# A change to a kernel

A Trainium2 kernel in raw Bass. Each change is traced through the code before it is run; then its result is given, and at the end why.

## The inputs

From the reference program:

~~~python
D_MODEL = 1024
BATCH = 1
SEQ = 1024
DEPTH = 1
DEC_BATCH = 1
DEC_SEQ = 64
PAST_LEN = 512
CHUNK = 64
CONV_W = 4
D_RNN = 1024
RG_BLOCKS = 8
RG_BW = D_RNN // RG_BLOCKS
RG_C = 8.0
D_ML = 2 * D_MODEL
H_ML = 8
DH_IN = D_ML // H_ML
DK = 128
DV = 256
D_FF = 4 * D_MODEL
EPS = 1e-6
IN_SIZES = (D_RNN, D_RNN, D_ML, D_ML, H_ML, H_ML, D_MODEL, D_MODEL)
D_IN_TOTAL = 2 * D_RNN + 2 * D_ML + 2 * H_ML + 2 * D_MODEL
kernel_name = 'hawk_mlstm_parallel_streaming_step'
~~~

The reference program's inputs, by name, type and shape:

~~~text
x_prompt: float32 [1, 1024, 1024]
x_sample: float32 [1, 64, 1024]
state_rglru_conv: float32 [1, 1, 3, 1024]
state_rglru_h: float32 [1, 1, 1024]
state_mlstm_conv: float32 [1, 1, 3, 2048]
state_mlstm_C: float32 [1, 1, 8, 256, 128]
state_mlstm_n: float32 [1, 1, 8, 128]
state_mlstm_m: float32 [1, 1, 8]
norm_mix: float32 [1, 1024]
w_in: float32 [1, 1024, 8208]
b_if: float32 [1, 16]
conv_rglru_w: float32 [1, 4, 1024]
conv_rglru_b: float32 [1, 1024]
rglru_wa: float32 [1, 8, 128, 128]
rglru_ba: float32 [1, 1024]
rglru_wx: float32 [1, 8, 128, 128]
rglru_bx: float32 [1, 1024]
rglru_lambda: float32 [1, 1024]
conv_mlstm_w: float32 [1, 4, 2048]
conv_mlstm_b: float32 [1, 2048]
mlstm_wq: float32 [1, 8, 256, 128]
mlstm_wk: float32 [1, 8, 256, 128]
mlstm_wv: float32 [1, 8, 256, 256]
w_branch_a: float32 [1, 1024, 1024]
w_branch_b: float32 [1, 2048, 1024]
w_out: float32 [1, 1024, 1024]
norm_mlp: float32 [1, 1024]
w_mlp_up: float32 [1, 1024, 4096]
w_mlp_down: float32 [1, 4096, 1024]
norm_final: float32 [1024]
~~~

## The kernel

This version passes the check below. Parts that the changes do not touch are left out, as marked.

~~~python
from contextlib import ExitStack
import numpy as np
import concourse.bass as bass
from concourse import mybir
F32 = mybir.dt.float32
F32R = mybir.dt.float32r
ACT = mybir.ActivationFunctionType
ALU = mybir.AluOpType
P = 128
D_MODEL = 1024
SEQ = 1024
DEC_SEQ = 64
CONV_W = 4
TAIL = CONV_W - 1
HEADS = 8
DK = 128
DV = 256
D_RNN = 1024
D_ML = HEADS * DV
D_FF = 4 * D_MODEL
EPS = 1e-6
RG_C = 8.0
KB = D_MODEL // P
GAP = 4
SAMPLE0 = SEQ + GAP
CARRY = SAMPLE0 - 1
COLS = SAMPLE0 + DEC_SEQ
TILES = 3
TW = COLS // TILES
BANK = 512
CH = 128
NCH = SEQ // CH + 1
KEY0 = [CH * c for c in range(NCH - 1)] + [COLS - CH]
COL0 = [CH * c for c in range(NCH - 1)] + [SAMPLE0]
VW = DV + 1
CLEN = [CH] * (NCH - 1) + [DEC_SEQ]
CHUNK = 512
W_RG = 0
W_GATES = W_RG + 5 * KB
W_AO = W_GATES + 2
W_X0 = W_AO + 4 * KB
W_HEAD = W_X0 + 4
PER_HEAD = 14
W_GB = W_HEAD + PER_HEAD * HEADS - 4
W_OUT = W_GB + 2 * KB
W_MLP = W_OUT + 2 * KB
GROUPS = D_FF // D_MODEL
W_END = W_MLP + 32 * GROUPS
A_RG, B_RG = 1, 1
A_G = A_RG + 2 * KB
B_G = B_RG + 2 * KB
A_AO, B_AO = A_G + 1, B_G
A_X0, B_X0 = A_AO + KB, B_AO + KB
A_HD, B_HD = A_X0 + 1, B_X0 + 1
A_GB, B_GB = A_HD + 8 * HEADS - 1, B_HD + 8 * HEADS - 1
A_WO, B_WO = A_GB + 4, B_GB + 4
A_ML, B_ML = A_WO + 4, B_WO + 4
A_N2 = A_ML + 4
A_N3 = A_ML + 8 * GROUPS + 1
S_ID = 0
S_MASK = 128
S_MASK8 = 256
S_RG = 320
S_ML = S_RG + 8 * 13
S_GAIN = S_ML + 16 * 8
S_N0 = S_GAIN + 24
S_BIF = S_N0 + 8
S_M0 = S_BIF + 1
S_COLS = S_M0 + 1
XC, R, I, TH, G, SQ, H, GG = range(8)
IG, LF, EM, FF, MASK, MM, AR, EE = range(8)
ROWS_DVE, ROWS_ACT = 18, 7
FREE = 1
GELU_C = 0.044715
GELU_K = 0.7978845608028654
def build(nc, x_t, small_d, rowmask_d, w_d, c0_d, rows_d, mixa_d, y_d, conv_d, hlast_d, c_d, n_d, m_d):
    outer = ExitStack()
    sb_in = lambda st, name, shape, dt=F32: st.enter_context(nc.sbuf_tensor(name, shape, dt))
    sb = lambda name, shape, dt=F32: sb_in(outer, name, shape, dt)
    sem = lambda name: outer.enter_context(nc.semaphore(name))
    ps = outer.enter_context(nc.psum_tensor("ps", [P, 8, BANK], F32))
    slot_a, slot_b = ps[:, 0:3, 0:TW], ps[:, 3:6, 0:TW]
    slots = [slot_a, slot_b]
    u_hi = sb("u_hi", [P, KB, COLS], F32R)
    u_lo = sb("u_lo", [P, KB, COLS], F32R)
    acc = sb("acc", [P, KB, COLS])
    w_raw = sb("w_raw", [P, 2, CHUNK])
    w_hi = sb("w_hi", [P, 2, CHUNK], F32R)
    w_lo = sb("w_lo", [P, 2, CHUNK], F32R)
    small = sb("small", [P, S_COLS])
    ones = sb("ones", [P, P])
    eps_c = sb("eps_c", [P, 1])
    warm = sb("warm", [P, 1])
    rstd = sb("rstd", [P, COLS])
    cso = sb("cso", [P, 24, 6])
    hso = sb("hso", [P, KB, 2])
    nso = sb("nso", [P, HEADS, 2])
    mso = sb("mso", [HEADS, 2])
    with ExitStack() as st:
        p0 = sb_in(st, "p0", [P, 4, COLS])
    with ExitStack() as st:
        ya_hi = sb_in(st, "ya_hi", [P, KB, COLS], F32R)
        ya_lo = sb_in(st, "ya_lo", [P, KB, COLS], F32R)
        rpre = sb_in(st, "rpre", [P, COLS + TAIL])
        rx_hi = sb_in(st, "rx_hi", [P, COLS], F32R)
        rx_lo = sb_in(st, "rx_lo", [P, COLS], F32R)
        c8 = sb_in(st, "c8", [P, 8, KB])
        rp = sb_in(st, "rp", [P, 13])
        rc8 = sb_in(st, "rc8", [P, 1])
        rcol = sb_in(st, "rcol", [P, NCH])
    with ExitStack() as st:
        yb_hi = sb_in(st, "yb_hi", [P, 2, COLS], F32R)
        yb_lo = sb_in(st, "yb_lo", [P, 2, COLS], F32R)
        xm_hi = sb_in(st, "xm_hi", [P, 2, COLS], F32R)
        xm_lo = sb_in(st, "xm_lo", [P, 2, COLS], F32R)
        preq = sb_in(st, "preq", [P, COLS + TAIL])
        vt = sb_in(st, "vt", [P, NCH * VW])
        bc = sb_in(st, "bc", [P, 3, COLS])
        cst = sb_in(st, "cst", [P, 2, VW])
        csm = sb_in(st, "csm", [P, VW])
        kt = sb_in(st, "kt", [P, 2, P])
        sw = sb_in(st, "sw", [P, 2, P])
        zw = sb_in(st, "zw", [P, 2, P])
        bp = sb_in(st, "bp", [P, 2, 8])
        ecol = sb_in(st, "ecol", [P, 2, NCH, HEADS])
        hcol = sb_in(st, "hcol", [P, 2, NCH])
# ... lines 127 to 136 left out
    vt3 = vt[:].rearrange("p (c v) -> p c v", v=VW)
    conv1, conv2 = vt[:, 0:COLS], vt[:, COLS:2 * COLS]
    s_small, s_rowmask, s_raw0, s_raw1 = sem("small_in"), sem("rowmask_in"), sem("raw0_in"), sem("raw1_in")
    s_raw = [s_raw0, s_raw1]
    s_x = [sem(f"x_in{j}") for j in range(KB)]
    s_whi, s_wlo = sem("chunk_hi"), sem("chunk_split")
    s_chunk = sem("chunk_multiplied")
    s_drA, s_drB = sem("slot_a_drained"), sem("slot_b_drained")
    s_dr = [s_drA, s_drB]
    s_va, s_k_mm, s_r_mm, s_bb = sem("v_first_mm"), sem("k_mm"), sem("r_mm"), sem("branch_b_even_mm")
    s_out = sem("stored")
    s_const, s_const_dve = sem("constants_set"), sem("pads_zeroed")
    r_cs, r_hs, m_cs2, m_dec = sem("rg_tails"), sem("rg_h_out"), sem("ml_tails"), sem("ml_decays")
    s_sq, s_ssum, s_norm, s_std, s_rstd, s_nhi, s_nlo = [sem(n) for n in (
        "squared", "squares_summed", "norm_mm", "std", "rstd", "normed_hi", "normed_lo")]
    n_diag, n_bc, n_out = sem("rstd_diagonals"), sem("rstd_broadcast_mm"), sem("rstd_out")
    s_sp, s_spv = sem("softplus_act"), sem("softplus_dve")
    (r_pre, r_tap0, r_g, r_xhi, r_sq, r_th, r_tg, r_a, r_gain, r_yhi) = [sem("rg_" + n) for n in (
        "pre", "tap0", "g", "x_hi", "sq", "th", "tg", "a", "gain", "y_hi")]
    (r_rp, r_pad, r_conv, r_xlo, r_inner, r_ix, r_a2, r_p, r_b, r_fix, r_scan, r_gg, r_y, r_ylo) = [
        sem("rg_" + n) for n in ("params", "pads", "conv", "x_lo", "inner", "ix", "a2", "p", "b", "carry",
                                 "scan", "gg", "y", "y_lo")]
    w_pre, w_act, w_dve, w_tr, w_col, w_colz, w_st = [sem("rows_" + n) for n in (
        "pre", "act", "dve", "transposed", "cols", "cols_zeroed", "stored")]
    ao_sig, ao_st = sem("ga_sigmoid"), sem("mix_a_stored")
    (m_xhi, m_tap0, m_sig, m_chi, m_v, m_e, m_kt, m_zs, m_yhi) = [sem("ml_" + n) for n in (
        "x_hi", "tap0", "sig", "c_hi", "v", "e", "kt", "zs", "y_hi")]
    (m_bp, m_pad, m_xlo, m_conv, m_silu, m_clo, m_hcol, m_mask, m_qw, m_sw, m_c, m_rec, m_hn, m_y, m_ylo,
     m_cs, m_no) = [sem("ml_" + n) for n in (
         "params", "pads", "x_lo", "conv", "silu", "c_lo", "head_cols", "masked", "qw", "scores_w", "state", "rec",
         "h", "y", "y_lo", "sample_n", "n_out")]
    m_s_mm, m_u_mm, m_o_mm = sem("scores_mm"), sem("state_mm"), sem("h_mm")
    m_one, m_z, m_oe = sem("ml_v_ones"), sem("ml_z"), sem("ml_o_out")
# ... lines 170 to 181 left out
    def as3(ap):
        return ap.rearrange("p (a b) -> p a b", a=TILES)
    def blk(t, n):
        if isinstance(n, int):
            return t[:, n, :]
        return t[:, bass.ds(n, 1), :].rearrange("p a c -> p (a c)")
    def gain(n):
        return small[:, S_GAIN + n:S_GAIN + n + 1]
    def gain2(n):
        if isinstance(n, int):
            return small[:, S_GAIN + KB + n:S_GAIN + KB + n + 1]
        return small[:, bass.ds(n + S_GAIN + KB, 1)]
    def a_up(g, half):
        return (A_ML if isinstance(g, int) and g == 0 else A_ML + 1, B_ML)[half] + 8 * g
    def loop(eng, n, body):
        with eng.Fori(0, n) as i:
            body(i)
# ... lines 199 to 205 left out
        def more(i):
            for c in range(2):
                src = w_d[bass.ds(sp.snap(2 * i + 2 + c), 1)].rearrange("a p m -> p (a m)")
                sp.wait_ge(s_wlo, 2 * i + c + 1)
                sp.dma_start(w_raw[:, c, :], src).then_inc(s_raw[c], 16)
# ... lines 211 to 226 left out
    def _(pool):
        nc.gpsimd.memset(ones[:], 1.0).then_inc(s_const, 1)
        nc.gpsimd.memset(eps_c[:], EPS).then_inc(s_const, 1)
        one = ones[:, 0:1].broadcast_to([P, CHUNK])
        pool.wait_ge(s_const, 1)
        def split(c, j, first):
            pool.wait_ge(s_raw[c], 16 * j + 16)
            if not first:
                pool.wait_ge(s_chunk, 2 * j + c - 1)
            nc.gpsimd.tensor_tensor(w_hi[:, c, :], w_raw[:, c, :], one, ALU.mult).then_inc(s_whi, 1)
            pool.wait_ge(s_whi, 2 * j + c + 1)
            nc.gpsimd.tensor_tensor(w_lo[:, c, :], w_raw[:, c, :], w_hi[:, c, :].bitcast(F32),
                                    ALU.subtract).then_inc(s_wlo, 1)
        split(0, 0, True)
        split(1, 0, True)
        def both(i):
            split(0, i + 1, False)
            split(1, i + 1, False)
        loop(pool, W_END // 2 - 1, both)
    @block.tensor
    def _(pe):
        def product(slot, blocks, rhs_hi, rhs_lo, before=None, done=None):
            last_k = len(blocks) - 1
            for k, (chunk, ws, off, last) in enumerate(blocks):
                if chunk is not None:
                    pe.wait_ge(s_wlo, chunk + 1)
                if before is not None:
                    before(k)
                hi, lo = w_hi[:, ws, off:off + P], w_lo[:, ws, off:off + P]
                for n, (w, r) in enumerate(((hi, rhs_hi), (hi, rhs_lo), (lo, rhs_hi))):
                    for t in range(TILES):
                        mm = nc.tensor.matmul(slots[slot][:, t, :], w, r(k)[:, t * TW:(t + 1) * TW],
                                              start=(k == 0 and n == 0), stop=(k == last_k and n == 2))
                if last:
                    mm.then_inc(s_chunk, 1)
                elif k == last_k and done is not None:
                    mm.then_inc(done, 1)
        def full(chunk):
            return [(chunk + k // 4 if k % 4 == 0 else None, k // 4, (k % 4) * P, k % 4 == 3) for k in range(KB)]
        def full_odd(chunk):
            return [(c, 1 - ws, off, last) for c, ws, off, last in full(chunk)]
        U = (lambda k: u_hi[:, k, :], lambda k: u_lo[:, k, :])
        def norm_sum(src, wait):
            wait()
            for t in range(TILES):
                mm = nc.tensor.matmul(slot_a[:, t, :], ones[:], src[:, t * TW:(t + 1) * TW], start=True, stop=True)
            mm.then_inc(s_norm, 1)
        def first_norm():
            pe.wait_ge(s_const, 2)
            pe.wait_ge(s_ssum, KB)
            for c in range(NCH):
                mm = nc.tensor.matmul(ps[:, 6, c:c + 1], p0[:, 2, KEY0[c]:KEY0[c] + CH], ones[:, 0:1],
                                      start=True, stop=True)
            mm.then_inc(s_norm, 1)
        def broadcast(t):
            pe.wait_ge(n_diag, 2)
            if t == 2:
                pe.wait_ge(n_out, 1)
            nc.tensor.matmul(ps[:, 6 + t % 2, 0:TW], ones[:], p0[:, 3, t * TW:(t + 1) * TW],
                             start=True, stop=True).then_inc(n_bc, 1)
        def rg(i, first=False):
            for half in range(2):
                start = first and half == 0
                c = W_RG + 10 * i + 5 * half
                pick = full_odd if half else full
                a0, b0 = A_RG + 4 * i + 2 * half, B_RG + 4 * i + 2 * half
                pe.wait_ge(s_drA, a0)
                product(0, pick(c), *U, before=(lambda k: pe.wait_ge(s_nlo, k + 1)) if start else None)
                pe.wait_ge(s_drB, b0)
                if start:
                    first_norm()
                product(1, pick(c + 2), *U, before=(lambda k: broadcast(k - 2) if 2 <= k < 5 else None)
                        if start else None)
                x = (lambda k: rx_hi[:], lambda k: rx_lo[:])
                pe.wait_ge(s_drA, a0 + 1)
                pe.wait_ge(r_xlo, 2 * i + half + 1)
                product(0, [(c + 4, half, 0, False)], *x, done=s_r_mm)
                pe.wait_ge(s_drB, b0 + 1)
                product(1, [(None, half, P, True)], *x)
        rg(0, True)
        with pe.Fori(1, KB // 2) as i:
            rg(i)
        pe.wait_ge(s_drA, A_G)
        product(0, full(W_GATES), *U)
        def ao(n):
            pe.wait_ge(s_drB, B_AO + n)
            product(1, full(W_AO + 4 * n), *U)
            pe.wait_ge(s_drA, A_AO + n)
            product(0, full(W_AO + 4 * n + 2), lambda k: ya_hi[:, k, :], lambda k: ya_lo[:, k, :],
                    before=lambda k: pe.wait_ge(r_ylo, k + 1 + FREE))
        loop(pe, KB, ao)
        pe.wait_ge(w_dve, ROWS_DVE)
        pe.wait_ge(w_act, ROWS_ACT)
        for r, row in enumerate((EE, MASK)):
            for c in range(NCH):
                o = (r * NCH + c) * HEADS
                mm = nc.tensor.transpose(ps[:, 6, o:o + HEADS], acc[0:HEADS, row, KEY0[c]:KEY0[c] + CH],
                                         small[0:HEADS, S_ID:S_ID + HEADS])
        mm.then_inc(w_tr, 1)
        def xm(chunk, a, b):
            pe.wait_ge(s_drA, a)
            product(0, full(chunk), *U)
            pe.wait_ge(s_drB, b)
            product(1, full(chunk + 2), *U)
        xm(W_X0, A_X0, B_X0)
        pe.wait_ge(w_colz, 1)
        def head(h, last):
            c0, a0, b0 = W_HEAD + PER_HEAD * h, A_HD + 8 * h, B_HD + 8 * h
            C = (lambda k: xc_hi[:, k, :], lambda k: xc_lo[:, k, :])
            pe.wait_ge(s_drA, a0)
            product(0, [(c0, 0, 0, False), (None, 0, P, False)], *C,
                    before=lambda k: pe.wait_ge(m_clo, 2 * h + k + 1), done=s_k_mm)
            pe.wait_ge(s_drB, b0)
            product(1, [(None, 0, 2 * P, False), (None, 0, 3 * P, True)], *C)
            pe.wait_ge(s_wlo, c0 + 2)
            pe.wait_ge(s_drA, a0 + 1)
            for c in range(NCH):
# ... lines 344 to 352 left out
                if c == 5:
                    mm.then_inc(s_va, 1)
            mm.then_inc(s_chunk, 1)
            def scores(c):
                if c == 0:
                    pe.wait_ge(s_drB, b0 + 1)
                    pe.wait_ge(s_drA, a0 + 2)
                k0, t0, n = KEY0[c], COL0[c], CLEN[c]
                nc.tensor.matmul(ps[:, 6 + c % 2, 0:n], kz[:, k0:k0 + CH], preq[:, t0:t0 + n], start=True, stop=True)
                nc.tensor.transpose(ps[:, 2 + 3 * (c % 2), 0:P], kz[:, k0:k0 + CH],
                                    small[:, S_ID:S_ID + P]).then_inc(m_s_mm, 1)
# ... lines 364 to 407 left out
            Y = (lambda k: yb_hi[:, k, :], lambda k: yb_lo[:, k, :])
            for m in range(KB):
                ws, off = (m // 2) % 2, (m % 2) * 2 * P
                first = c1 + m // 2 if m % 2 == 0 else None
                pe.wait_ge(s_dr[m % 2], (b1 if m % 2 else a1) + m // 2)
                product(m % 2, [(first, ws, off, False), (None, ws, off + P, m % 2 == 1)], *Y,
                        before=lambda k: pe.wait_ge(m_ylo, 2 * h + k + 1), done=s_bb)
        loop(pe, HEADS - 1, lambda h: head(h, False))
        head(HEADS - 1, True)
        def gb(i):
            for half in range(2):
                pe.wait_ge(s_dr[half], (A_GB, B_GB)[half] + i)
                product(half, full(W_GB + 4 * i + 2 * half), *U)
        loop(pe, KB // 2, gb)
        A = (lambda k: act_hi[:, k, :], lambda k: act_lo[:, k, :])
        def wo(i):
            for half in range(2):
                pe.wait_ge(s_dr[half], (A_WO, B_WO)[half] + i)
                product(half, full(W_OUT + 4 * i + 2 * half), *A, before=lambda k: pe.wait_ge(g_lo, k + 1))
        loop(pe, KB // 2, wo)
        def up(g, a):
            def pair(i):
                for half in range(2):
                    pe.wait_ge(s_dr[half], (a, B_ML)[half] + 8 * g + i)
                    product(half, full(W_MLP + 32 * g + 4 * i + 2 * half), *U,
                            before=lambda k: pe.wait_ge(s_nlo, KB + k + 1))
            loop(pe, KB // 2, pair)
        def down(g):
            def pair(i):
                for half in range(2):
                    pe.wait_ge(s_dr[half], (A_ML + 1, B_ML)[half] + 8 * g + 4 + i)
                    product(half, full(W_MLP + 32 * g + 16 + 4 * i + 2 * half), *A,
                            before=lambda k: pe.wait_ge(h_lo, 8 * g + k + 1 + FREE))
            loop(pe, KB // 2, pair)
        def n2():
            pe.wait_ge(s_drA, A_N2)
            pe.wait_ge(o_ssum, KB)
        def group(g):
            up(g, A_ML + 1)
            down(g)
# ... lines 448 to 452 left out
        def n3():
            pe.wait_ge(s_drA, A_N3)
            pe.wait_ge(f_ssum, KB)
        norm_sum(tmp[:, 1, :], n3)
    @block.scalar
    def _(act):
        def a(out, in_, f, inc, **kw):
            nc.scalar.activation(out, in_, f, **kw).then_inc(inc, 1)
        act.sem_inc(s_drA, 1)
        act.sem_inc(s_drB, 1)
        act.sem_inc(ao_st, 16)
        act.sem_inc(m_cout, 16)
        act.wait_ge(s_const, 2)
        act.wait_ge(s_small, 16)
        act.wait_ge(s_spv, 1)
        a(c8[:, 2, :], c8[:, 1, :], ACT.Exp, s_sp, scale=-1.0)
        for j in range(KB):
            act.wait_ge(s_x[j], 16)
            a(u_hi[:, j, :], acc[:, j, :], ACT.Copy, s_nhi, scale=gain(j))
            if j >= 2:
                act.wait_ge(s_ssum, j - 1)
            a(p0[:, j % 2, :], acc[:, j, :], ACT.Square, s_sq)
        def std(n, dst):
            act.wait_ge(s_norm, n + 1)
            nc.scalar.activation(as3(dst), slot_a, ACT.Sqrt, scale=1.0 / D_MODEL, bias=eps_c[:, 0:1])\
                .then_inc(s_drA, 1)
        act.wait_ge(s_norm, 1)
        a(rcol[:], ps[:, 6, 0:NCH], ACT.Sqrt, s_std, scale=1.0 / D_MODEL, bias=eps_c[:, 0:1])
        for t in range(TILES):
            act.wait_ge(n_bc, t + 1)
            a(rstd[:, t * TW:(t + 1) * TW], ps[:, 6 + t % 2, 0:TW], ACT.Copy, n_out)
        def convolve(n):
            act.wait_ge(r_pad, n + 1)
            a(acc[:, XC, :], rpre[:, 0:COLS], ACT.Identity, r_tap0, scale=rp[:, 0:1], bias=rp[:, 4:5])
        def x_hi(n):
            act.wait_ge(r_conv, TAIL * n + TAIL)
            a(rx_hi[:], acc[:, XC, :], ACT.Copy, r_xhi)
        def gates_out(n):
            act.wait_ge(s_r_mm, n + 1)
            nc.scalar.activation(as3(acc[:, R, :]), slot_a, ACT.Sigmoid, bias=rp[:, 5:6]).then_inc(s_drA, 1)
            act.wait_ge(s_chunk, W_RG + 5 * n + 5)
            nc.scalar.activation(as3(acc[:, I, :]), slot_b, ACT.Sigmoid, bias=rp[:, 6:7]).then_inc(s_drB, 1)
        def y_hi(n):
            act.wait_ge(r_y, n + 1)
            a(blk(ya_hi, n), acc[:, GG, :], ACT.Copy, r_yhi)
        def rg(n, last):
            act.wait_ge(s_drB, B_RG + 2 * n + 1)
            a(acc[:, SQ, :], acc[:, G, :], ACT.Square, r_sq)
            act.wait_ge(s_drA, A_RG + 2 * n + 2)
            a(acc[:, TH, :], acc[:, R, :], ACT.Tanh, r_th, scale=rc8[:, 0:1])
            act.wait_ge(r_inner, n + 1)
            a(acc[:, SQ, :], acc[:, SQ, :], ACT.Tanh, r_tg, scale=GELU_C * GELU_K)
            act.wait_ge(r_th, n + 1)
            a(acc[:, R, :], acc[:, R, :], ACT.Exp, r_a, scale=rc8[:, 0:1])
            if not last:
                act.wait_ge(r_ix, n + 1)
                convolve(n + 1)
            act.wait_ge(r_p, n + 1)
            a(acc[:, TH, :], acc[:, TH, :], ACT.Sqrt, r_gain, scale=-1.0)
            if not last:
                x_hi(n + 1)
                nc.scalar.activation(warm[:], eps_c[:], ACT.Sigmoid).then_inc(s_warm, 1)
                act.wait_ge(r_scan, n + 1)
                gates_out(n + 1)
            y_hi(n)
# ... lines 518 to 526 left out
        a(row(IG), row(IG), ACT.Identity, w_act, bias=small[0:HEADS, S_BIF:S_BIF + 1])
        act.wait_ge(s_drA, A_AO)
        a(row(LF), acc[32:32 + HEADS, LF, :], ACT.Identity, w_act, bias=small[32:32 + HEADS, S_BIF:S_BIF + 1])
        def ao(n):
            act.wait_ge(s_drB, B_AO + n + 1)
            a(rpre[:, 0:COLS], rpre[:, 0:COLS], ACT.Sigmoid, ao_sig)
            dst = mixa_d[bass.ds(n, 1)].rearrange("a p c -> p (a c)")
            act.wait_ge(s_drA, A_AO + n + 1)
            act.dma_start(dst, rpre[:, 0:COLS]).then_inc(ao_st, 16)
        act.wait_ge(w_dve, 1)
        a(row(EM), row(EM), ACT.Exp, w_act, scale=-1.0)
        act.wait_ge(w_act, 3)
        a(row(EM), row(EM), ACT.Ln, w_act, bias=ones[0:HEADS, 0:1])
        ao(0)
        act.wait_ge(w_dve, 7)
        a(row(EM), row(MM), ACT.Exp, w_act, scale=-1.0)
# ... lines 543 to 551 left out
        def xm(h):
            for cb in range(2):
                act.wait_ge(m_pad, 4 * h + 2 * cb + 2)
                a(xm_hi[:, cb, :], preq[:, TAIL:], ACT.Copy, m_xhi)
                if cb:
                    act.wait_ge(m_clo, 2 * h + 1)
                a(conv1, preq[:, 0:COLS], ACT.Identity, m_tap0, scale=bp[:, cb, 0:1], bias=bp[:, cb, 4:5])
                act.wait_ge(m_conv, TAIL * (2 * h + cb) + TAIL)
                a(conv2, conv1, ACT.Sigmoid, m_sig)
                act.wait_ge(m_silu, 2 * h + cb + 1)
                a(xc_hi[:, cb, :], conv1, ACT.Copy, m_chi)
        def load_head(h):
            one = bass.ds(h, 1)
            src = rows_d[one].rearrange("a r c -> a (r c)")
            act.dma_start(bc[:, 0:2, :].rearrange("p r c -> p (r c)"),
                          src[:, 0:2 * COLS].broadcast_to([P, 2 * COLS])).then_inc(m_bc, 16)
            act.dma_start(csm[:, 0:DV], c0_d[one].rearrange("a p v -> p (a v)")).then_inc(m_c0, 16)
        act.wait_ge(s_chunk, W_X0 + 2)
        act.wait_ge(w_st, 48)
        act.wait_ge(ao_st, 16 * KB + 16)
# ... lines 572 to 574 left out
        def head(h, last):
# ... lines 576 to 578 left out
            nc.scalar.activation(as3(kz), slot_a, ACT.Copy).then_inc(s_drA, 1)
            act.wait_ge(s_chunk, c0 + 1)
            nc.scalar.activation(as3(preq[:, 0:COLS]), slot_b, ACT.Copy, scale=float(DK) ** -0.5)\
                .then_inc(s_drB, 1)
# ... lines 583 to 589 left out
            nc.scalar.activation(vt3[:, 0:6, 0:DV], half_v(0, 6), ACT.Copy).then_inc(s_drA, 1)
            act.wait_ge(s_chunk, c0 + 2)
            nc.scalar.activation(vt3[:, 6:NCH, 0:DV], half_v(3, NCH - 6), ACT.Copy).then_inc(s_drB, 1)
            def keys(c):
                act.wait_ge(m_s_mm, NCH * h + c + 1)
                if c >= 2:
                    act.wait_ge(m_u_mm, NCH * h + c - 1)
                a(kt[:, c % 2, :], ps[:, 2 + 3 * (c % 2), 0:P], ACT.Copy, m_kt, scale=hcol[:, 1, c:c + 1])
# ... lines 598 to 627 left out
        def load(dram, n, dst, inc):
            act.dma_start(dst, dram[bass.ds(n, 1)].rearrange("a p c -> p (a c)")).then_inc(inc, 16)
        for half in range(2):
            load(mixa_d, half, tmp[:, 2 + half, :], g_in[half])
        def gb(i, last):
            for half in range(2):
                n = 2 * i + half
                act.wait_ge(s_dr[half], (A_GB, B_GB)[half] + i + 1)
                a(tmp[:, half, :], tmp[:, half, :], ACT.Sigmoid, g_sig)
                act.wait_ge(g_mix, n + 1)
                a(blk(act_hi, n), tmp[:, half, :], ACT.Copy, g_hi)
                if not last:
                    load(mixa_d, n + 2, tmp[:, 2 + half, :], g_in[half])
# ... lines 641 to 645 left out
        def wo(i, last):
            for half in range(2):
                n = 2 * i + half
                act.wait_ge(s_dr[half], (A_WO, B_WO)[half] + i + 1)
                a(blk(u_hi, n), blk(acc, n), ACT.Identity, s_nhi, scale=gain2(n))
                a(tmp[:, 2, :], blk(acc, n), ACT.Square, o_sq)
                if not last:
                    load(x_t, n + 2, tmp[:, half, :], o_in[half])
        loop(act, KB // 2 - 1, lambda i: wo(i, False))
        wo(KB // 2 - 1, True)
        def up(g):
            def pair(i):
                for half in range(2):
                    j = 8 * g + 2 * i + half
                    act.wait_ge(s_chunk, W_MLP + 32 * g + 4 * i + 2 * half + 2)
                    act.wait_ge(h_s, j - 1 + 2 * FREE)
                    nc.scalar.activation(as3(tmp[:, half, :]), slots[half], ACT.Relu).then_inc(s_dr[half], 1)
                    act.wait_ge(s_dr[half], a_up(g, half) + i + 1)
                    a(blk(act_hi, 2 * i + half), tmp[:, half, :], ACT.Square, h_hi)
            loop(act, KB // 2, pair)
        up(0)
        act.wait_ge(s_norm, 2)
        nc.scalar.activation(as3(tmp[:, 3, :]), slot_a, ACT.Identity, scale=1.0 / D_MODEL, bias=eps_c[:, 0:1])\
            .then_inc(s_drA, 1)
        with act.Fori(1, GROUPS) as g:
            up(g)
        def final(i):
            for half in range(2):
                n = 2 * i + half
                act.wait_ge(h_acc, KB * (GROUPS - 1) + n + 1 + FREE)
                a(tmp[:, 0, :], blk(acc, n), ACT.Square, f_sq)
        loop(act, KB // 2, final)
        std(2, tmp[:, 3, :])
    @block.vector
    def _(dve):
        V = nc.vector
        def stt(out, in0, scalar, in1, op0, op1, inc):
            V.scalar_tensor_tensor(out, in0, scalar, in1, op0, op1).then_inc(inc, 1)
        def tt(out, in0, in1, op, inc):
            V.tensor_tensor(out, in0, in1, op).then_inc(inc, 1)
# ... lines 686 to 688 left out
        dve.sem_inc(h_acc, FREE)
        V.memset(rpre[:, 0:TAIL], 0.0).then_inc(s_const_dve, 1)
        dve.wait_ge(s_small, 16)
        lam = small[:, S_RG + 7:S_RG + 13 * KB:13]
        c = [c8[:, j, :] for j in range(8)]
        steps = [
            lambda: V.scalar_tensor_tensor(c[1], lam, -1.0, lam, ALU.mult, ALU.max),
            lambda: V.tensor_scalar(c[3], c[2], 2.0, None, ALU.add),
            lambda: V.reciprocal(c[4], c[3]),
            lambda: V.tensor_tensor(c[5], c[2], c[4], ALU.mult),
            lambda: V.tensor_tensor(c[6], c[5], c[5], ALU.mult),
            lambda: V.tensor_scalar(c[7], c[6], 1.0 / 15, None, ALU.mult),
        ] + [
            (lambda k=k: V.scalar_tensor_tensor(c[7], c[7], 1.0 / k, c[6], ALU.add, ALU.mult))
            for k in (13, 11, 9, 7, 5, 3)
        ] + [
            lambda: V.scalar_tensor_tensor(c[3], c[7], 1.0, c[5], ALU.add, ALU.mult),
            lambda: V.tensor_tensor(c[4], c[1], lam, ALU.subtract),
            lambda: V.tensor_scalar(c[4], c[4], -RG_C / 2, None, ALU.mult),
            lambda: V.scalar_tensor_tensor(c[0], c[3], -2 * RG_C, c[4], ALU.mult, ALU.add),
        ]
        steps[0]().then_inc(s_spv, 1)
        def rest(slot, dst, inc):
            tt(as3(dst), slot, as3(rstd[:]), ALU.mult, inc)
        for j in range(KB):
            dve.wait_ge(s_nhi, j + 1)
            stt(u_lo[:, j, :], acc[:, j, :], gain(j), u_hi[:, j, :].bitcast(F32), ALU.mult, ALU.subtract, s_nlo)
            dve.wait_ge(s_sq, j + 1)
            if j == 0:
                V.tensor_copy(p0[:, 2, :], p0[:, 0, :]).then_inc(s_ssum, 1)
            else:
                dve.wait_ge(s_ssum, j)
                tt(p0[:, 2, :], p0[:, 2, :], p0[:, j % 2, :], ALU.add, s_ssum)
        dve.wait_ge(s_std, 1)
        V.reciprocal(rcol[:], rcol[:]).then_inc(s_rstd, 1)
        dve.wait_ge(s_rstd, 1)
        ident = small[:, S_ID:S_ID + P]
        full_w, rest_w = NCH - 1, COLS - SEQ
        tt(p0[:, 3, 0:SEQ].rearrange("p (c t) -> p c t", t=CH),
           ident.rearrange("p (a t) -> p a t", a=1).broadcast_to([P, full_w, CH]),
           rcol[:, 0:full_w].rearrange("p (c a) -> p c a", a=1).broadcast_to([P, full_w, CH]), ALU.mult, n_diag)
        V.tensor_scalar(p0[:, 3, SEQ:], ident[:, CH - rest_w:], rcol[:, NCH - 1:NCH], None, ALU.mult)\
            .then_inc(n_diag, 1)
        dve.wait_ge(s_sp, 1)
        for k, step in enumerate(steps[1:]):
            dve.wait_ge(s_spv, k + 1)
            step().then_inc(s_spv, 1)
        dve.wait_ge(s_spv, len(steps))
        dve.wait_ge(s_const_dve, 1)
        dve.wait_ge(n_out, TILES)
        def tails(pre, n, inc):
            o = cso[:, bass.ds(n, 1), :].rearrange("p a s -> p (a s)")
            V.tensor_copy(o[:, 0:TAIL], pre[:, SEQ:SEQ + TAIL]).then_inc(inc, 1)
            V.tensor_copy(o[:, TAIL:], pre[:, COLS:COLS + TAIL]).then_inc(inc, 1)
        def convolve(n):
            V.tensor_copy(rp[:], small[:, bass.ds(13 * n + S_RG, 13)]).then_inc(r_rp, 1)
            V.tensor_copy(rc8[:], c8[:, 0, bass.ds(n, 1)]).then_inc(r_rp, 1)
            dve.wait_ge(s_chunk, W_RG + 5 * n + 2)
            rest(slot_a, rpre[:, TAIL:], s_drA)
            dve.wait_ge(r_rp, 2 * n + 2)
            dve.wait_ge(s_drA, A_RG + 2 * n + 1)
            V.tensor_copy(rpre[:, SAMPLE0:SAMPLE0 + TAIL], rp[:, 8:8 + TAIL]).then_inc(r_pad, 1)
            tails(rpre, n, r_cs)
            for k in range(1, CONV_W):
                dve.wait_ge(r_tap0, n + 1)
                if k > 1:
                    dve.wait_ge(r_conv, TAIL * n + k - 1)
                stt(acc[:, XC, :], rpre[:, k:k + COLS], rp[:, k:k + 1], acc[:, XC, :], ALU.mult, ALU.add, r_conv)
        def gr_out(n):
            dve.wait_ge(s_chunk, W_RG + 5 * n + 4)
            rest(slot_b, acc[:, G, :], s_drB)
        def x_lo(n):
            dve.wait_ge(r_xhi, n + 1)
            dve.wait_ge(r_conv, TAIL * n + TAIL)
            tt(rx_lo[:], acc[:, XC, :], rx_hi[:].bitcast(F32), ALU.subtract, r_xlo)
        def inner(n):
            dve.wait_ge(r_sq, n + 1)
            stt(acc[:, SQ, :], acc[:, SQ, :], 1.0 / GELU_C, acc[:, G, :], ALU.add, ALU.mult, r_inner)
        def ix(n):
            dve.wait_ge(s_drB, B_RG + 2 * n + 2)
            tt(acc[:, I, :], acc[:, I, :], acc[:, XC, :], ALU.mult, r_ix)
        def rg(n, last):
            inner(n)
            dve.wait_ge(r_tg, n + 1)
            dve.wait_ge(r_ylo, n + FREE)
            stt(acc[:, GG, :], acc[:, SQ, :], 1.0, acc[:, G, :], ALU.add, ALU.mult, r_gg)
            dve.wait_ge(r_a, n + 1)
            tt(acc[:, H, :], acc[:, R, :], acc[:, R, :], ALU.mult, r_a2)
            dve.wait_ge(r_a2, n + 1)
            stt(acc[:, TH, :], acc[:, H, :], 1.0, acc[:, TH, :], ALU.add, ALU.mult, r_p)
            if not last:
                convolve(n + 1)
            dve.wait_ge(r_gain, n + 1)
            dve.wait_ge(r_ix, n + 1)
            tt(acc[:, I, :], acc[:, I, :], acc[:, TH, :], ALU.mult, r_b)
            dve.wait_ge(r_b, n + 1)
            V.memset(acc[:, R, CARRY:CARRY + 1], 0.0).then_inc(r_fix, 1)
            V.tensor_copy(acc[:, I, CARRY:CARRY + 1], h0(n)).then_inc(r_fix, 1)
            if not last:
                x_lo(n + 1)
            dve.wait_ge(r_fix, 2 * n + 2)
            V.tensor_tensor_scan(acc[:, H, :], acc[:, R, :], acc[:, I, :], 0.0, ALU.mult, ALU.add)\
                .then_inc(r_scan, 1)
            if not last:
                gr_out(n + 1)
            dve.wait_ge(r_scan, n + 1)
            o = hso[:, bass.ds(n, 1), :].rearrange("p a s -> p (a s)")
            V.tensor_copy(o[:, 0:1], acc[:, H, SEQ - 1:SEQ]).then_inc(r_hs, 1)
            V.tensor_copy(o[:, 1:2], acc[:, H, COLS - 1:COLS]).then_inc(r_hs, 1)
            dve.wait_ge(r_gg, n + 1)
            stt(acc[:, GG, :], acc[:, GG, :], 0.5, acc[:, H, :], ALU.mult, ALU.mult, r_y)
            if not last:
                ix(n + 1)
            dve.wait_ge(r_y, n + 1)
            dve.wait_ge(r_yhi, n + 1)
            tt(blk(ya_lo, n), acc[:, GG, :], blk(ya_hi, n).bitcast(F32), ALU.subtract, r_ylo)
# ... lines 805 to 814 left out
        def ends(j, first, n):
            e = acc[0:HEADS, j, first:first + CH * n].rearrange("p (c t) -> p c t", t=CH)[:, :, CH - 1:CH]
            return e.broadcast_to([HEADS, n, CH])
# ... lines 818 to 838 left out
        assert len(row_steps) == ROWS_DVE
        dve.wait_ge(s_chunk, W_GATES + 2)
        dve.wait_ge(r_yhi, KB)
        tt(as3(row(IG)), slot_a[0:HEADS], as3(rstd[0:HEADS]), ALU.mult, w_pre)
        tt(as3(acc[32:32 + HEADS, LF, :]), slot_a[32:32 + HEADS], as3(rstd[32:32 + HEADS]), ALU.mult, s_drA)
        dve.wait_ge(w_act, 2)
        def some_rows(first, end):
            for k in range(first, end):
                if k:
                    dve.wait_ge(w_dve, k)
                if k == 1:
                    dve.wait_ge(w_act, 4)
                if k == 2:
                    dve.wait_ge(s_rowmask, 16)
                row_steps[k]().then_inc(w_dve, 1)
        def ao(n):
            dve.wait_ge(s_chunk, W_AO + 4 * n + 2)
            dve.wait_ge(ao_st, 16 * n + 16)
            rest(slot_b, rpre[:, 0:COLS], s_drB)
            dve.wait_ge(ao_sig, n + 1)
            dve.wait_ge(s_chunk, W_AO + 4 * n + 4)
            o = as3(rpre[:, 0:COLS])
            tt(o, slot_a, o, ALU.mult, s_drA)
        some_rows(0, 7)
        ao(0)
        some_rows(7, ROWS_DVE)
        with dve.Fori(1, KB) as n:
            ao(n)
        dve.wait_ge(w_tr, 1)
        V.tensor_copy(ecol[:].rearrange("p r c h -> p (r c h)"), ps[:, 6, 0:2 * NCH * HEADS]).then_inc(w_col, 1)
        dve.wait_ge(w_col, 1)
        V.memset(ecol[0:CH - DEC_SEQ, 1, NCH - 1, :], 0.0).then_inc(w_colz, 1)
        dve.wait_ge(w_st, 48)
        V.memset(acc[:], 0.0).then_inc(s_zero, 1)
        dve.wait_ge(w_colz, 1)
        dve.wait_ge(s_zero, 1)
        def xm(h, chunk, drained, between=lambda step: None):
            V.tensor_copy(bp[:].rearrange("p a b -> p (a b)"), small[:, bass.ds(16 * h + S_ML, 16)])\
                .then_inc(m_bp, 1)
            dve.wait_ge(m_bp, h + 1)
            for cb in range(2):
                other = between if cb else (lambda step: None)
                dve.wait_ge(s_chunk, chunk + 2 * cb + 2)
                rest(slots[cb], preq[:, TAIL:], s_dr[cb])
                dve.wait_ge(s_dr[cb], drained[cb])
                V.tensor_copy(preq[:, SAMPLE0:SAMPLE0 + TAIL], bp[:, cb, 5:5 + TAIL]).then_inc(m_pad, 1)
                V.memset(preq[:, 0:TAIL], 0.0).then_inc(m_pad, 1)
                tails(preq, 2 * h + cb + KB, m_cs2)
                dve.wait_ge(m_xhi, 2 * h + cb + 1)
                tt(xm_lo[:, cb, :], preq[:, TAIL:], xm_hi[:, cb, :].bitcast(F32), ALU.subtract, m_xlo)
                other(0)
                for k in range(1, CONV_W):
                    dve.wait_ge(m_tap0, 2 * h + cb + 1)
                    if k > 1:
                        dve.wait_ge(m_conv, TAIL * (2 * h + cb) + k - 1)
                    stt(conv1, preq[:, k:k + COLS], bp[:, cb, k:k + 1], conv1, ALU.mult, ALU.add, m_conv)
                    if k == 2:
                        other(1)
                other(2)
                dve.wait_ge(m_sig, 2 * h + cb + 1)
                tt(conv1, conv1, conv2, ALU.mult, m_silu)
                other(3)
                dve.wait_ge(m_chi, 2 * h + cb + 1)
                dve.wait_ge(m_silu, 2 * h + cb + 1)
                tt(xc_lo[:, cb, :], conv1, xc_hi[:, cb, :].bitcast(F32), ALU.subtract, m_clo)
        xm(0, W_X0, (A_HD, B_HD))
        def head(h, last):
            c0, a0, b0 = W_HEAD + PER_HEAD * h, A_HD + 8 * h, B_HD + 8 * h
            V.tensor_copy(hcol[:].rearrange("p r c -> p (r c)"),
                          ecol[:, :, :, bass.ds(h, 1)].rearrange("p r c a -> p (r c a)")).then_inc(m_hcol, 1)
            V.tensor_copy(csm[:, DV:], small[:, bass.ds(h + S_N0, 1)]).then_inc(m_cs, 1)
            dve.wait_ge(m_clo, 2 * h + 2)
            V.memset(vt3[:, :, DV:], 1.0).then_inc(m_one, 1)
            dve.wait_ge(m_bc, 16 * h + 16)
            V.tensor_copy(dec[:, 0:NCH - 1], bc[:, 1, CH - 1:SEQ:CH]).then_inc(m_dec, 1)
            V.tensor_copy(dec[:, NCH - 1:], bc[:, 1, COLS - 1:COLS]).then_inc(m_dec, 1)
            dve.wait_ge(m_hcol, h + 1)
            for c in range(NCH):
                t, n = slice(COL0[c], COL0[c] + CLEN[c]), CLEN[c]
                mask = small[:, S_MASK:S_MASK + n] if c < NCH - 1 else small[:, S_MASK8:S_MASK8 + n]
                stt(bc[:, 0, t], bc[:, 0, t], hcol[:, 0, c:c + 1], mask, ALU.add, ALU.add, m_mask)
            dve.wait_ge(s_drB, b0 + 1)
            dve.wait_ge(m_dec, 2 * h + 2)
            tt(bc[:, 1, :], bc[:, 1, :], preq[:, 0:COLS], ALU.mult, m_qw)
            def weigh(c):
                t0, n = COL0[c], CLEN[c]
                dve.wait_ge(m_s_mm, NCH * h + c + 1)
                dve.wait_ge(m_e, 2 * h + 2)
                if c >= 2:
                    dve.wait_ge(m_o_mm, NCH * h + c - 1)
                tt(sw[:, c % 2, 0:n], ps[:, 6 + c % 2, 0:n], bc[:, 0, t0:t0 + n], ALU.mult, m_sw)
            weigh(0)
            weigh(1)
# ... lines 932 to 972 left out
            dve.wait_ge(m_hn, h + 1)
            dve.wait_ge(s_chunk, c0 + 4)
            rest(slot_a, kz, s_drA)
            dve.wait_ge(s_chunk, c0 + 6)
            rest(slot_b, preq[:, 0:COLS], s_drB)
            dve.wait_ge(m_zs, 2 * h + 1)
            tt(bc[:, 0, :], bc[:, 0, :], kz, ALU.mult, m_y)
            dve.wait_ge(m_zs, 2 * h + 2)
            tt(bc[:, 1, :], bc[:, 1, :], preq[:, 0:COLS], ALU.mult, m_y)
            for cb in range(2):
                dve.wait_ge(m_y, 2 * h + cb + 1)
                dve.wait_ge(m_yhi, 2 * h + cb + 1)
                tt(yb_lo[:, cb, :], bc[:, cb, :], yb_hi[:, cb, :].bitcast(F32), ALU.subtract, m_ylo)
            cy = c0 + (6 if last else 10)
            def add(m):
                if m % 2 == 0:
                    dve.wait_ge(s_bb, 4 * h + m // 2 + 1)
                else:
                    dve.wait_ge(s_chunk, cy + m // 2 + 1)
                tt(as3(acc[:, m, :]), slots[m % 2], as3(acc[:, m, :]), ALU.add, s_dr[m % 2])
            done = 0
            if not last:
                done = 4
                xm(h + 1, c0 + 6, (a0 + 4, b0 + 4), add)
            for m in range(done, KB):
                add(m)
        loop(dve, HEADS - 1, lambda h: head(h, False))
        head(HEADS - 1, True)
        dve.wait_ge(s_drA, A_GB)
        dve.wait_ge(s_drB, B_GB)
        def gb(i):
            for half in range(2):
                n = 2 * i + half
                dve.wait_ge(s_chunk, W_GB + 2 * n + 2)
                rest(slots[half], tmp[:, half, :], s_dr[half])
                dve.wait_ge(g_sig, n + 1)
                tt(tmp[:, half, :], tmp[:, half, :], blk(acc, n), ALU.mult, g_t)
                dve.wait_ge(g_t, n + 1)
                dve.wait_ge(g_in[half], 16 * i + 16)
                tt(tmp[:, half, :], tmp[:, half, :], tmp[:, 2 + half, :], ALU.add, g_mix)
                dve.wait_ge(g_mix, n + 1)
                dve.wait_ge(g_hi, n + 1)
# ... lines 1015 to 1018 left out
        def wo(i):
            for half in range(2):
                n = 2 * i + half
                dve.wait_ge(s_chunk, W_OUT + 2 * n + 2)
                dve.wait_ge(o_in[half], 16 * i + 16)
                tt(as3(blk(acc, n)), slots[half], as3(tmp[:, half, :]), ALU.add, s_dr[half])
                dve.wait_ge(s_dr[half], (A_WO, B_WO)[half] + i + 1)
                dve.wait_ge(s_nhi, KB + n + 1)
                stt(blk(u_lo, n), blk(acc, n), gain2(n), blk(u_hi, n).bitcast(F32), ALU.mult, ALU.subtract, s_nlo)
                dve.wait_ge(o_sq, n + 1)
                tt(tmp[:, 3, :], tmp[:, 3, :], tmp[:, 2, :], ALU.add, o_ssum)
                dve.wait_ge(o_ssum, n + 1)
        loop(dve, KB // 2, wo)
        def up(g):
            def pair(i):
                dve.wait_ge(h_acc, KB * g + FREE)
                for half in range(2):
                    j = 8 * g + 2 * i + half
                    dve.wait_ge(s_dr[half], a_up(g, half) + i + 1)
                    dve.wait_ge(h_lo, j + FREE)
                    tt(tmp[:, 2, :], tmp[:, half, :], tmp[:, half, :], ALU.mult, h_s)
                    dve.wait_ge(h_s, j + 1 + 2 * FREE)
                    dve.wait_ge(h_hi, j + 1)
                    tt(blk(act_lo, 2 * i + half), tmp[:, 2, :],
                       blk(act_hi, 2 * i + half).bitcast(F32), ALU.subtract, h_lo)
            loop(dve, KB // 2, pair)
        def down(g, last=False):
            def pair(i):
                dve.wait_ge(h_lo, 8 * g + 8 + FREE)
                for half in range(2):
                    n = 2 * i + half
                    dve.wait_ge(s_chunk, W_MLP + 32 * g + 16 + 2 * n + 2)
                    dve.wait_ge(h_acc, KB * g + n + FREE)
                    tt(as3(tmp[:, 2, :]), slots[half], as3(tmp[:, 3, :]), ALU.mult, s_dr[half])
                    dve.wait_ge(s_dr[half], (A_ML + 1, B_ML)[half] + 8 * g + 4 + i + 1)
                    tt(blk(acc, n), blk(acc, n), tmp[:, 2, :], ALU.add, h_acc)
                    if last:
# ... lines 1056 to 1078 left out
def kernel(**inputs):
# ... lines 1080 to 1087 left out
    def tiles(w):
        k, m = w.shape
        t = w.reshape(k // (4 * P), 4, P, m // P, P).transpose(3, 0, 2, 1, 4)
        return t.reshape(m // P, k // (4 * P), P, CHUNK)
    w_in = x["w_in"][0]
    at = np.cumsum([0, D_RNN, D_RNN, D_ML, D_ML, HEADS, HEADS, D_MODEL, D_MODEL])
# ... lines 1094 to 1157 left out
    given = {k: nc.dram_tensor("in_" + k, v.shape, F32, kind="ExternalInput").ap() for k, v in arrays.items()}
    made = {k: nc.dram_tensor("out_" + k, s, F32, kind=kind).ap() for k, s, kind in (
# ... lines 1160 to 1181 left out
~~~

## The check

Each version is built for the chip and then run in the instruction-level simulator with its race detector on. The run must end, and the outputs must be finite and agree with the reference within bounds. A version can fail by a data race, a semaphore race, a deadlock, NaN or inf, wrong values, a read of memory that it has not written, or a refusal by the build. The simulator fills memory that was never written with NaN and refuses most reads of bytes that still belong to an earlier tile. The race detector takes semaphore waits and drains, with what follows from them, as order. Queue order serves between TensorE's matmuls and transposes, except in the row-tile case below; on another engine it does not order a compute instruction's write after an earlier compute instruction's read, whatever the distance. It also counts as data races, when nothing orders them, two engines on one PSUM bank and 32-partition quadrant, reads included; two matmuls from different row tiles of one tiling mode into one bank and quadrant; and two Pool instructions in which different Q7 cores both read or both write the same 16 partitions, the cores being counted from each operand's start partition. A wait on an engine's compute instruction covers its earlier compute instructions. Most reads of SBUF or PSUM bytes last written under another tensor's name are refused, padding included.

## Change 1, to the kernel above

~~~diff
--- before.py
+++ after.py
@@ -97,7 +97,7 @@
     nso = sb("nso", [P, HEADS, 2])
     mso = sb("mso", [HEADS, 2])
     with ExitStack() as st:
-        p0 = sb_in(st, "p0", [P, 4, COLS])
+        p0 = sb_in(st, "p0", [P, 3, COLS])
     with ExitStack() as st:
         ya_hi = sb_in(st, "ya_hi", [P, KB, COLS], F32R)
         ya_lo = sb_in(st, "ya_lo", [P, KB, COLS], F32R)
@@ -108,6 +108,7 @@
         rp = sb_in(st, "rp", [P, 13])
         rc8 = sb_in(st, "rc8", [P, 1])
         rcol = sb_in(st, "rcol", [P, NCH])
+        nsum = sb_in(st, "nsum", [P, 4 * NCH])
     with ExitStack() as st:
         yb_hi = sb_in(st, "yb_hi", [P, 2, COLS], F32R)
         yb_lo = sb_in(st, "yb_lo", [P, 2, COLS], F32R)
@@ -149,7 +150,7 @@
     r_cs, r_hs, m_cs2, m_dec = sem("rg_tails"), sem("rg_h_out"), sem("ml_tails"), sem("ml_decays")
     s_sq, s_ssum, s_norm, s_std, s_rstd, s_nhi, s_nlo = [sem(n) for n in (
         "squared", "squares_summed", "norm_mm", "std", "rstd", "normed_hi", "normed_lo")]
-    n_diag, n_bc, n_out = sem("rstd_diagonals"), sem("rstd_broadcast_mm"), sem("rstd_out")
+    n_sum, n_diag, n_bc, n_out = sem("square_sums_added"), sem("rstd_diagonals"), sem("rstd_broadcast_mm"), sem("rstd_out")
     s_sp, s_spv = sem("softplus_act"), sem("softplus_dve")
     (r_pre, r_tap0, r_g, r_xhi, r_sq, r_th, r_tg, r_a, r_gain, r_yhi) = [sem("rg_" + n) for n in (
         "pre", "tap0", "g", "x_hi", "sq", "th", "tg", "a", "gain", "y_hi")]
@@ -271,18 +272,19 @@
             for t in range(TILES):
                 mm = nc.tensor.matmul(slot_a[:, t, :], ones[:], src[:, t * TW:(t + 1) * TW], start=True, stop=True)
             mm.then_inc(s_norm, 1)
-        def first_norm():
+        def first_norm(j):
             pe.wait_ge(s_const, 2)
-            pe.wait_ge(s_ssum, KB)
+            pe.wait_ge(s_sq, j + 1)
             for c in range(NCH):
-                mm = nc.tensor.matmul(ps[:, 6, c:c + 1], p0[:, 2, KEY0[c]:KEY0[c] + CH], ones[:, 0:1],
+                o = NCH * j + c
+                mm = nc.tensor.matmul(ps[:, 6, o:o + 1], p0[:, j % 2, KEY0[c]:KEY0[c] + CH], ones[:, 0:1],
                                       start=True, stop=True)
-            mm.then_inc(s_norm, 1)
+            mm.then_inc(s_ssum, 1)
         def broadcast(t):
             pe.wait_ge(n_diag, 2)
             if t == 2:
                 pe.wait_ge(n_out, 1)
-            nc.tensor.matmul(ps[:, 6 + t % 2, 0:TW], ones[:], p0[:, 3, t * TW:(t + 1) * TW],
+            nc.tensor.matmul(ps[:, 6 + t % 2, 0:TW], ones[:], p0[:, 2, t * TW:(t + 1) * TW],
                              start=True, stop=True).then_inc(n_bc, 1)
         def rg(i, first=False):
             for half in range(2):
@@ -291,10 +293,14 @@
                 pick = full_odd if half else full
                 a0, b0 = A_RG + 4 * i + 2 * half, B_RG + 4 * i + 2 * half
                 pe.wait_ge(s_drA, a0)
-                product(0, pick(c), *U, before=(lambda k: pe.wait_ge(s_nlo, k + 1)) if start else None)
+                def ready(k):
+                    if k:
+                        first_norm(k - 1)
+                    pe.wait_ge(s_nlo, k + 1)
+                product(0, pick(c), *U, before=ready if start else None)
                 pe.wait_ge(s_drB, b0)
                 if start:
-                    first_norm()
+                    first_norm(KB - 1)
                 product(1, pick(c + 2), *U, before=(lambda k: broadcast(k - 2) if 2 <= k < 5 else None)
                         if start else None)
                 x = (lambda k: rx_hi[:], lambda k: rx_lo[:])
@@ -473,11 +479,11 @@
                 act.wait_ge(s_ssum, j - 1)
             a(p0[:, j % 2, :], acc[:, j, :], ACT.Square, s_sq)
         def std(n, dst):
-            act.wait_ge(s_norm, n + 1)
+            act.wait_ge(s_norm, n)
             nc.scalar.activation(as3(dst), slot_a, ACT.Sqrt, scale=1.0 / D_MODEL, bias=eps_c[:, 0:1])\
                 .then_inc(s_drA, 1)
-        act.wait_ge(s_norm, 1)
-        a(rcol[:], ps[:, 6, 0:NCH], ACT.Sqrt, s_std, scale=1.0 / D_MODEL, bias=eps_c[:, 0:1])
+        act.wait_ge(n_sum, 3)
+        a(rcol[:], rcol[:], ACT.Sqrt, s_std, scale=1.0 / D_MODEL, bias=eps_c[:, 0:1])
         for t in range(TILES):
             act.wait_ge(n_bc, t + 1)
             a(rstd[:, t * TW:(t + 1) * TW], ps[:, 6 + t % 2, 0:TW], ACT.Copy, n_out)
@@ -713,21 +719,21 @@
         for j in range(KB):
             dve.wait_ge(s_nhi, j + 1)
             stt(u_lo[:, j, :], acc[:, j, :], gain(j), u_hi[:, j, :].bitcast(F32), ALU.mult, ALU.subtract, s_nlo)
-            dve.wait_ge(s_sq, j + 1)
-            if j == 0:
-                V.tensor_copy(p0[:, 2, :], p0[:, 0, :]).then_inc(s_ssum, 1)
-            else:
-                dve.wait_ge(s_ssum, j)
-                tt(p0[:, 2, :], p0[:, 2, :], p0[:, j % 2, :], ALU.add, s_ssum)
+        dve.wait_ge(s_ssum, KB)
+        tt(nsum[:], ps[:, 6, 0:4 * NCH], ps[:, 6, 4 * NCH:8 * NCH], ALU.add, n_sum)
+        dve.wait_ge(n_sum, 1)
+        tt(nsum[:, 0:2 * NCH], nsum[:, 0:2 * NCH], nsum[:, 2 * NCH:], ALU.add, n_sum)
+        dve.wait_ge(n_sum, 2)
+        tt(rcol[:], nsum[:, 0:NCH], nsum[:, NCH:2 * NCH], ALU.add, n_sum)
         dve.wait_ge(s_std, 1)
         V.reciprocal(rcol[:], rcol[:]).then_inc(s_rstd, 1)
         dve.wait_ge(s_rstd, 1)
         ident = small[:, S_ID:S_ID + P]
         full_w, rest_w = NCH - 1, COLS - SEQ
-        tt(p0[:, 3, 0:SEQ].rearrange("p (c t) -> p c t", t=CH),
+        tt(p0[:, 2, 0:SEQ].rearrange("p (c t) -> p c t", t=CH),
            ident.rearrange("p (a t) -> p a t", a=1).broadcast_to([P, full_w, CH]),
            rcol[:, 0:full_w].rearrange("p (c a) -> p c a", a=1).broadcast_to([P, full_w, CH]), ALU.mult, n_diag)
-        V.tensor_scalar(p0[:, 3, SEQ:], ident[:, CH - rest_w:], rcol[:, NCH - 1:NCH], None, ALU.mult)\
+        V.tensor_scalar(p0[:, 2, SEQ:], ident[:, CH - rest_w:], rcol[:, NCH - 1:NCH], None, ALU.mult)\
             .then_inc(n_diag, 1)
         dve.wait_ge(s_sp, 1)
         for k, step in enumerate(steps[1:]):
@@ -875,29 +881,33 @@
         def xm(h, chunk, drained, between=lambda step: None):
             V.tensor_copy(bp[:].rearrange("p a b -> p (a b)"), small[:, bass.ds(16 * h + S_ML, 16)])\
                 .then_inc(m_bp, 1)
+            def xm_out(cb):
+                dve.wait_ge(s_chunk, chunk + 2 * cb + 2)
+                rest(slots[cb], preq[:, TAIL:], s_dr[cb])
+            xm_out(0)
             dve.wait_ge(m_bp, h + 1)
             for cb in range(2):
                 other = between if cb else (lambda step: None)
-                dve.wait_ge(s_chunk, chunk + 2 * cb + 2)
-                rest(slots[cb], preq[:, TAIL:], s_dr[cb])
                 dve.wait_ge(s_dr[cb], drained[cb])
                 V.tensor_copy(preq[:, SAMPLE0:SAMPLE0 + TAIL], bp[:, cb, 5:5 + TAIL]).then_inc(m_pad, 1)
                 V.memset(preq[:, 0:TAIL], 0.0).then_inc(m_pad, 1)
                 tails(preq, 2 * h + cb + KB, m_cs2)
                 dve.wait_ge(m_xhi, 2 * h + cb + 1)
                 tt(xm_lo[:, cb, :], preq[:, TAIL:], xm_hi[:, cb, :].bitcast(F32), ALU.subtract, m_xlo)
-                other(0)
                 for k in range(1, CONV_W):
+                    other(k - 1)
                     dve.wait_ge(m_tap0, 2 * h + cb + 1)
                     if k > 1:
                         dve.wait_ge(m_conv, TAIL * (2 * h + cb) + k - 1)
                     stt(conv1, preq[:, k:k + COLS], bp[:, cb, k:k + 1], conv1, ALU.mult, ALU.add, m_conv)
-                    if k == 2:
-                        other(1)
-                other(2)
+                other(3)
                 dve.wait_ge(m_sig, 2 * h + cb + 1)
                 tt(conv1, conv1, conv2, ALU.mult, m_silu)
-                other(3)
+                if cb == 0:
+                    dve.wait_ge(m_conv, TAIL * (2 * h + 1))
+                    dve.wait_ge(m_xlo, 2 * h + 1)
+                    xm_out(1)
+                other(4)
                 dve.wait_ge(m_chi, 2 * h + cb + 1)
                 dve.wait_ge(m_silu, 2 * h + cb + 1)
                 tt(xc_lo[:, cb, :], conv1, xc_hi[:, cb, :].bitcast(F32), ALU.subtract, m_clo)
@@ -992,7 +1002,7 @@
                 tt(as3(acc[:, m, :]), slots[m % 2], as3(acc[:, m, :]), ALU.add, s_dr[m % 2])
             done = 0
             if not last:
-                done = 4
+                done = 5
                 xm(h + 1, c0 + 6, (a0 + 4, b0 + 4), add)
             for m in range(done, KB):
                 add(m)
~~~

### Trace

1. The diff, hunk by hunk.
 - `p0` goes from 4 rows to 3. `nsum` [P, 36] and semaphore `n_sum` are new.
 - PE: `first_norm(j)` reads `p0[:, j % 2]`, writes bank 6 columns 9j to 9j+8 and increments `s_ssum`, no longer `s_norm`. `broadcast` reads row 2. `ready(k)` places the calls inside product 0.
 - ACT: `std` waits for `n` instead of `n + 1`. The first Sqrt reads `rcol` after `n_sum` 3.
 - DVE: the running sum of squares goes, and three adds through `nsum` arrive. The diagonals go to row 2.
 - DVE `xm`: `xm_out(0)` and `xm_out(1)` are moved, `other` runs at steps 0 to 4, and `done` becomes 5.

2. Sizes. COLS = 1028 + 64 = 1092, TW = 364, NCH = 9. The printed tensors can be added in bytes per partition. Outer: 69888 (u), 34944 (acc), 12288 (w), 2344 (small), 512 + 4 + 4, 4368, 576, 64, 64, 8, giving 125064. Second stack: 69888 + 4380 + 8736 + 256 + 52 + 4 + 36 + 144 = 83496. Together they make 208560, under the about 212,800 that remain after the scratch. Lines 127 to 136 are unseen, so the sum covers the printed tensors only.

3. Can `ACT.Square` overwrite a `p0` row that PE still reads? Trip j = 2 waits `s_ssum` >= 1, which is `first_norm(0)` complete, the reader of row 0. Trip j = 7 waits 6, meaning `first_norm(5)` is done with row 1. The last matmul carries the increment, and PE completes matmuls in order. Closed.

4. Does the interleaving lock up? PE runs block 0 after `s_nlo` 1, then `first_norm(0)` after `s_sq` 1, then waits `s_nlo` 2. ACT gives `s_nhi` 2 and `s_sq` 2 with no `s_ssum` wait, and its j = 2 Square needs only `first_norm(0)`. DVE's `u_lo` loop needs only `s_nhi`. `first_norm(7)` follows product 0 and needs `s_sq` 8, whose Square waited for `s_ssum` 6. No cycle.

5. Bank 6. Each one-column matmul has `start=True`, which clears bits over the bank but leaves data, and nothing accumulates there. Product 0 lives in banks 0 to 2. DVE reads bank 6 after `s_ssum` 8, and `broadcast(0)` writes it after `n_diag` 2, behind DVE's chain. `broadcast(2)` still has `n_out` 1. Ordered.

6. Operands of the new add: `tt(nsum[:], ps[:, 6, 0:4 * NCH], ps[:, 6, 4 * NCH:8 * NCH], ALU.add, n_sum)`. Both tensor inputs are in PSUM. The Trainium skill's PSUM page says a VectorE instruction may take at most one, and that given two the chip reads the second as zeros and reports no error. Blocks 4 to 7 would then drop out of the norm, making rstd too large by about sqrt(2). That is a fault in value; whether the builder refuses it is not shown.

7. The other two adds use SBUF and wait `n_sum` 1 and 2. ACT's Sqrt waits 3, DVE's reciprocal waits `s_std` 1. `nsum[:, 0:18]` is rewritten in place with equal indices. These are written before read.

8. Row 2 of `p0` is written by the diagonals and read by broadcasts. `dve.wait_ge(n_out, TILES)` follows before the recurrent stage writes aliased storage. Closed.

9. `s_norm` lost one increment, so every wait on it must be listed. Formerly: `first_norm` gave 1, the n2 sum 2, the n3 sum 3. The waits were `act.wait_ge(s_norm, 1)` (removed), `act.wait_ge(s_norm, 2)` after `up(0)`, and `std(2, ...)` at 3. Now n2 gives 1 and n3 gives 2, and `std(2, ...)` waits 2, which matches. The middle wait is in no hunk and still reads `act.wait_ge(s_norm, 2)`.

10. Could hidden lines supply the missing increment? Lines 448 to 452 are left out and presumably hold the n2 `norm_sum`. They are unchanged. An additional earlier increment there would have let the old `std` wait of 3 pass before n3, so the passing counts fit one increment. This inference is strong, though the call itself is unseen.

11. Does anything release ACT at that wait? The activation behind it reads `slot_a` and would increment `s_drA`. PE `n2` waits `A_N2` = A_ML + 4, reached by the four even `up(0)` drains; its sum makes `s_norm` 1. PE's `down(0)` first waits `s_drA` >= `A_ML + 1 + 4` = A_ML + 5. The missing increment is exactly ACT's, behind its wait. DVE in `down(0)` waits `s_chunk` at W_MLP + 18, which PE cannot give. The only second increment is `norm_sum(tmp[:, 1, :], n3)`, behind `A_N3` and all of `down`. The cycle is ACT on `s_norm` 2, PE on `s_drA`, and n3 behind PE.

12. `xm`: may `xm_out(1)` overwrite `preq` early? ACT's readers are covered by DVE's waits on `m_xhi` 2h+1 and `m_tap0` 2h+1. DVE's own taps and tails are covered by `dve.wait_ge(m_conv, TAIL * (2 * h + 1))`, and `xm_lo` by `m_xlo`. ACT's next `preq` copy waits for pads written after `s_dr[1]` reaches `drained[1]`. No race.

13. The adds at cb = 1 are k-1 = 0, 1, 2, then 3, then 4: five, agreeing with `done = 5`. Both xm drains precede them, as PE's slot order wants. Chunks c0+6 to c0+9 precede `cy = c0 + 10`. Balanced; with `last`, `done` is 0 and all eight run.

14. Two faults remain. The two-PSUM add damages values without a reported error on the chip, or might be refused at build. The stale `s_norm` wait stops ACT on every schedule, before any comparison of outputs. The forecast is a deadlock in the MLP stage, with a build refusal of the PSUM operands as the main alternative.

Verdict before the run: it deadlocks (chance of passing: 3 in 100).

### Result

The version was refused by the build.

~~~text
AssertionError: tensor_tensor: in0 and in1 cannot both be in PSUM; an instruction reads at most one non-scalar input from PSUM (copy one to SBUF first)
  line 1174, in kernel: build(nc, given["x_t"], given["small"], given["rowmask"], given["w"], given["c0"], made["rows"],
  line 685, in build: @block.vector
  line 723, in _: tt(nsum[:], ps[:, 6, 0:4 * NCH], ps[:, 6, 4 * NCH:8 * NCH], ALU.add, n_sum)
  line 691, in tt: V.tensor_tensor(out, in0, in1, op).then_inc(inc, 1)
~~~

## Trying a fix

Step 6 found it: at line 723 `tt` passes `ps[:, 6, 0:4 * NCH]` as in0 and `ps[:, 6, 4 * NCH:8 * NCH]` as in1, both in PSUM. Steps 9 to 11 found a second fault, the stale `act.wait_ge(s_norm, 2)`, which the refusal hides.

~~~diff
--- before.py
+++ after.py
@@ -483,5 +483,5 @@
             nc.scalar.activation(as3(dst), slot_a, ACT.Sqrt, scale=1.0 / D_MODEL, bias=eps_c[:, 0:1])\
                 .then_inc(s_drA, 1)
-        act.wait_ge(n_sum, 3)
+        act.wait_ge(n_sum, 4)
         a(rcol[:], rcol[:], ACT.Sqrt, s_std, scale=1.0 / D_MODEL, bias=eps_c[:, 0:1])
         for t in range(TILES):
@@ -671,5 +671,5 @@
             loop(act, KB // 2, pair)
         up(0)
-        act.wait_ge(s_norm, 2)
+        act.wait_ge(s_norm, 1)
         nc.scalar.activation(as3(tmp[:, 3, :]), slot_a, ACT.Identity, scale=1.0 / D_MODEL, bias=eps_c[:, 0:1])\
             .then_inc(s_drA, 1)
@@ -721,8 +721,10 @@
             stt(u_lo[:, j, :], acc[:, j, :], gain(j), u_hi[:, j, :].bitcast(F32), ALU.mult, ALU.subtract, s_nlo)
         dve.wait_ge(s_ssum, KB)
-        tt(nsum[:], ps[:, 6, 0:4 * NCH], ps[:, 6, 4 * NCH:8 * NCH], ALU.add, n_sum)
+        V.tensor_copy(nsum[:], ps[:, 6, 0:4 * NCH]).then_inc(n_sum, 1)
         dve.wait_ge(n_sum, 1)
+        tt(nsum[:], nsum[:], ps[:, 6, 4 * NCH:8 * NCH], ALU.add, n_sum)
+        dve.wait_ge(n_sum, 2)
         tt(nsum[:, 0:2 * NCH], nsum[:, 0:2 * NCH], nsum[:, 2 * NCH:], ALU.add, n_sum)
-        dve.wait_ge(n_sum, 2)
+        dve.wait_ge(n_sum, 3)
         tt(rcol[:], nsum[:, 0:NCH], nsum[:, NCH:2 * NCH], ALU.add, n_sum)
         dve.wait_ge(s_std, 1)
~~~

The copy puts blocks 0 to 3 in `nsum`, so each add has at most one PSUM input. `n_sum` now reaches 4, and both engines' waits follow it. No storage is added. ACT's `s_norm` waits become 1 and 2, matching the two remaining sums and releasing `down(0)`. The remaining risk is a left-out line that waits on a changed count, or a race in the reordered `xm`; neither shows in the printed code. Chance of passing: 86 in 100.

The patched version passed the check.

The run confirms that the build accepts the operands and that outputs agree with the reference; the patched version was not run on a chip. The patch cures the fault and gives up no part of the change; it adds one copy and one wait to the Vector chain. The `s_norm` hunk was tried only together with the others, so no run proves that hunk alone, nor the deadlock it is meant to remove.

## Why change 1 failed

The deciding rule is that a VectorE instruction takes at most one tensor input from PSUM. It stands in the message and on the Trainium skill's PSUM page. The assertion is raised while `build` constructs the instruction, so no semaphore is ever waited on.

Before the change the sum of squares was kept in `p0[:, 2, :]`, in SBUF, and `rest` paired one PSUM slot with `rstd`, so these lines never had two PSUM inputs.

On a chip. The build refuses this version, so no program exists and nothing reaches a chip.

The trace in hindsight. Step 6 quoted the rule but left the build open ("whether the builder refuses it is not shown"). Step 14 then ranked the deadlock first because it comes "before any comparison of outputs". It named a build refusal only as the main alternative, although a refusal comes before any run and so before any deadlock. The check builds each version before simulating it, and its list of failures includes a refusal by the build.

The second fault, in steps 9 to 11, fits the printed counts, although the call that gives the n2 sum is in left-out lines, as step 10 notes: `first_norm` no longer increments `s_norm`, and PE needs the drain behind ACT's wait at `A_ML + 5`. That deadlock was not run. The patched version does not have it: it waits with `act.wait_ge(s_norm, 1)`. The space sum in step 2 recounts to the same 208560 bytes.

To carry over. When a change moves partial sums into PSUM and combines them with a Vector instruction, such as `tensor_tensor`, check that at most one tensor input is in PSUM. Rank an operand fault that the build can refuse ahead of any deadlock in the run, since the build comes first.
